# A change to a kernel

A Trainium2 kernel in raw Bass. Each change is traced through the code before it is run; then its result is given, and at the end why.

## The inputs

From the reference program:

~~~python
D_MODEL = 1024
BATCH = 1
SEQ = 256
DEPTH = 1
CONV_A_WIDTH = 512
CONV_A_K = 3
DN_HEADS = 8
DN_DK = 128
DN_DV = 128
DN_CONV_K = 5
CHUNK = 64
DN_QK = DN_HEADS * DN_DK
DN_VW = DN_HEADS * DN_DV
N_BRANCH = 2
D_FF = 2816
N_MOD = 9
EPS = 1e-6
SPLIT_SIZES = (
    CONV_A_WIDTH,
    CONV_A_WIDTH,
    CONV_A_WIDTH,
    2 * DN_QK + DN_VW,
    DN_VW,
    4 * DN_HEADS,
    N_BRANCH * D_MODEL,
)
IN_COLS = sum(SPLIT_SIZES)
SPLIT_OFFSETS = tuple(int(v) for v in np.cumsum(SPLIT_SIZES)[:-1])
DEPTH_2 = 2
N_META = 16
RMS_EPS = 1e-6
D_FF_2 = 4 * D_MODEL
N_EVEN = (DEPTH_2 + 1) // 2
N_ODD = DEPTH_2 // 2
RWKV_HEAD = 64
RWKV_WIDTH = D_MODEL // 2
RWKV_HEADS = RWKV_WIDTH // RWKV_HEAD
DECAY_RANK = 64
ICLR_RANK = 64
GATE_RANK = 128
GN_EPS = RWKV_HEAD * 1e-5
POOL_WIDTH = D_MODEL - RWKV_WIDTH
POOL_WINDOWS = (2, 4, 8, 16)
POOL_GROUPS = len(POOL_WINDOWS)
POOL_GROUP_W = POOL_WIDTH // POOL_GROUPS
EVEN_IN = SHIFT_WIDTH + POOL_WIDTH
DIFF_HEADS = 8
SUBLN_EPS = 1e-5
def setup_inputs(seed=0):
    out = dict(first_inputs(seed))
    for name, value in second_inputs(seed + 1).items():
        if name != "x":
            out[name + "_2"] = value
    return out
def setup_inputs(seed=0):
    import zlib
    import numpy as np
    out = dict(_drawn_inputs(seed))
    spreads = {}
    factors = {'norm_ffn1': 4.367,
     'dn_norm': 35.334,
     'norm_ffn2': 29.41,
     'ev_w_up_2': 2.985,
     'ev_a0_2': 3.246,
     'ev_k_k_2': 102.653,
     'ev_ln_b_2': 3.651,
     'norm_mix': 3.01}
    for name, (base, spread) in spreads.items():
        noise = np.random.default_rng([zlib.crc32(name.encode()), seed]).standard_normal(out[name].shape)
        drawn = base * np.exp(spread * noise) if base else spread * noise
        out[name] = __import__('jax').numpy.asarray(drawn.astype(out[name].dtype))
    for name, factor in factors.items():
        out[name] = (out[name] * factor).astype(out[name].dtype)
    return out
~~~

## The kernel

This version passes the check below. Parts that the changes do not touch are left out, as marked.

~~~python
from contextlib import ExitStack
import numpy as np
import concourse.bass as bass
from concourse import mybir
F32 = mybir.dt.float32
F32R = mybir.dt.float32r
ALU = mybir.AluOpType
ACT = mybir.ActivationFunctionType
AX = mybir.AxisListType
P = 128
D = 1024
DT = D // P
# ... lines 13 to 20 left out
SLAB_K = 8
SLAB_N = 256
# ... lines 23 to 34 left out
def at(i, step, base):
    return base if i is None else i * step + base
# ... lines 37 to 48 left out
class Section:
    def __init__(self, name, pairs, kts, pick, rs=1, taker="dve", ada0=None, flat=False):
        self.name, self.pairs, self.kts, self.pick, self.rs = name, pairs, kts, pick, rs
        self.g = len(kts)
        self.ada0, self.flat = ada0, flat
# ... lines 54 to 60 left out
    def add(self, sec, between=()):
        sec.r0, sec.s0, sec.o0 = len(self.raw), self.s, self.o
        sec.t0 = self.taken[sec.taker]
# ... lines 64 to 74 left out
        self.s += sec.pairs * sec.g
        self.o += sec.pairs
        self.sections.append(sec)
        return sec
def tiles_of(w):
    return w.reshape(-1, P, w.shape[-1]).transpose(1, 0, 2)
def by_cols(name, kts, layer=0, c0=0):
    first = [sum(kts[:g]) for g in range(len(kts))]
    def pick(arrays, n, g):
        w = tiles_of(arrays[name][layer])
        return w[:, first[g]:first[g] + kts[g], c0 + n * SLAB_N:c0 + (n + 1) * SLAB_N]
    return pick
def by_halves(name, n0=0):
    def pick(arrays, n, g):
        w = tiles_of(arrays[name][0])
        half = w.shape[2] // 2
        return np.concatenate([w[:, :, j * half + (n0 + n) * P:j * half + (n0 + n + 1) * P] for j in range(2)], 2)
    return pick
def by_parts(name, firsts):
    def pick(arrays, n, g):
        c0 = firsts[n // 4] + n % 4 * SLAB_N
        return tiles_of(arrays[name][0])[:, :, c0:c0 + SLAB_N]
    return pick
def ada_slabs(arrays, n, g):
    k = ADA_N // SLAB_N
    return tiles_of(arrays["w_ada"][0])[:, SLAB_K // k * (n % k):SLAB_K // k * (n % k + 1), (n // k) * ADA_N:(n // k + 1) * ADA_N]
def by_tiles(name, order):
    def pick(arrays, n, g):
        return tiles_of(arrays[name][0])[:, :, order[n] * SLAB_N:(order[n] + 1) * SLAB_N]
    return pick
EV_ORDER = (6, 2, 3, 0, 1, 4, 5)
NEEDED = P
# ... lines 107 to 112 stand in the diff
Z0 = 3 * CA + 3 * QK
DECAY = float(np.exp(-0.5))
GATE0 = Z0 + QK + 32
def make_plan():
    plan = Plan()
    ada_sec = Section("ada", ADA_SLABS, [8], ada_slabs)
    ada_order = [(ada_sec, m, 0) for m in range(ADA_SLABS)]
    plan.raw += ada_order[:UPFRONT]
    K8 = [8]
    S = {}
    def add(name, pairs, pick, kts=K8, between=(), **kw):
        S[name] = plan.add(Section(name, pairs, kts, pick, **kw), between)
    def w_in(c0):
        return by_cols("w_in", K8, 0, c0)
    add("up1", FF1T, by_halves("w_ffn1_up"), between=ada_order[UPFRONT:UPFRONT + BESIDE_UP], rs=2, ada0=UPFRONT)
    add("down1", 4, by_cols("w_ffn1_down", [8, 8, 6]), [8, 8, 6])
    add("ca_c", 2, w_in(CA), between=ada_order[UPFRONT + BESIDE_UP:ADA_LATE], rs=2, taker="act")
    add("ca_v", 2, w_in(2 * CA))
    add("ca_b", 2, w_in(0))
    add("qkv", 12, by_parts("w_in", [3 * CA + QK, 3 * CA + 2 * QK, 3 * CA]), taker="act", flat=True)
    add("z", 4, w_in(Z0), taker="act")
    add("gates0", 4, w_in(GATE0), taker="act")
    add("gates1", 4, w_in(GATE0 + D), taker="act")
    add("a_out", 4, by_cols("w_a_out", [4]), [4])
    add("b_out", 4, by_cols("w_b_out", K8))
    add("w_out", 4, by_cols("w_out", K8))
    late = ADA_SLABS - ADA_LATE
    add("up2a", late, by_halves("w_ffn2_up"), between=ada_order[ADA_LATE:], rs=2, ada0=ADA_LATE)
    add("up2b", FF1T - late, by_halves("w_ffn2_up", late))
    add("down2", 4, by_cols("w_ffn2_down", [8, 8, 6]), [8, 8, 6])
    add("ev_s", 7, by_tiles("ev_w_in_2", EV_ORDER), taker="act", flat=True)
    add("ev_u", 2, by_cols("ev_w_in_2", K8, 0, SHIFTED * P), taker="act")
# ... lines 145 to 157 left out
    for r, (sec, n, g) in enumerate(plan.raw):
# ... lines 159 to 182 left out
def constants():
    j, i = np.arange(P)[:, None], np.arange(P)[None, :]
    parts = {
        "ones": np.ones((P, P)),
# ... lines 187 to 212 left out
def build(nc, t, plan, S, const_cols, place):
    with ExitStack() as ctx:
# ... lines 215 to 221 left out
        def end_of_stage():
            with nc.Block() as block:
                @block.sync
                def _(sp):
                    nums = sorted(s.num for s in stage_sems)
                    first = nums[0]
                    for a, b in zip(nums, nums[1:] + [None]):
                        if b != a + 1:
                            sp.sem_clear(range(first, a + 1))
                            first = b
# ... lines 232 to 236 left out
        w_hi = sb("w_hi", [P, 2, SLAB_K, SLAB_N], F32R)
# ... lines 238 to 246 left out
        x1_hi, x1_lo = close_tiles(x_hi), close_tiles(x_lo)
        def x_of(L):
            return (x_hi, x_lo) if L == T2 else (x1_hi, x1_lo)
# ... lines 250 to 258 left out
        def const(name, rows=P):
            a, b = place[name]
            return cst[0:rows, a:b]
        ident = const("ident")
# ... lines 263 to 272 left out
        raw_used = sem("raw_used")
# ... lines 274 to 279 left out
        ada_sum = sem("ada_sum")
# ... lines 281 to 333 left out
        def split_hi(act, nxt):
            if nxt is None:
                return
            sec, g, (r, r_at, s, s_at, landed) = nxt
# ... lines 338 to 340 left out
            nc.scalar.activation(w_hi[:, s_at % 2, 0:kt], raw[:, r_at % RING, 0:kt], ACT.Copy).then_inc(hi_done, 1)
        def split_lo(dve, nxt):
            if nxt is None:
                return
            sec, g, (r, r_at, s, s_at, landed) = nxt
            kt = sec.kts[g]
            dve.wait_ge(hi_done, s + 1)
            nc.vector.tensor_tensor(w_lo[:, s_at % 2, 0:kt], raw[:, r_at % RING, 0:kt],
                                    w_hi[:, s_at % 2, 0:kt].bitcast(F32), ALU.subtract).then_inc(raw_used, 1)
# ... lines 350 to 352 left out
            per = sec.g * sec.rs
            return 4 if per == 1 or sec.rs == 2 else 2 if per in (2, 4) else sec.pairs
        def split_hi_ahead(act, sec):
            split_hi(act, following(sec, None, unroll_of(sec), 0, 0, sec.pairs == 1))
        def act_pairs(act, sec, take, peeled=1, ahead=False, whole=True):
            U = unroll_of(sec)
            def body(i, u, last):
                for g in range(sec.g):
                    if not (ahead and i is None and u == 0 and g == 0):
                        split_hi(act, following(sec, i, U, u, g, last))
                    if g == 0 and (i is not None or u):
                        take(i, u - 1, U)
            each_pair(act, sec.pairs, U, body, peeled=peeled)
            if whole:
                take(None, sec.pairs - 1, U)
        def split_lo_ahead(dve, sec):
            split_lo(dve, following(sec, None, unroll_of(sec), 0, 0, sec.pairs == 1))
        def dve_pairs(dve, sec, take, between=None, ahead=False, whole=True):
            U = unroll_of(sec)
            def body(i, u, last):
                for g in range(sec.g):
                    if between:
                        between(i, u, U)
                    if not (ahead and i is None and u == 0 and g == 0):
                        split_lo(dve, following(sec, i, U, u, g, last))
                    if g == 0 and (i is not None or u):
                        take(i, u - 1, U)
            each_pair(dve, sec.pairs, U, body, peeled=1)
            if whole:
                take(None, sec.pairs - 1, U)
        def out_bank(sec, u, j):
            return banks[2 * ((sec.o0 + u) % 2) + j]
        def keep_busy(stationary, moving, times, bank=7):
            for _ in range(times):
                nc.tensor.matmul(banks[bank][:, 0:moving.shape[-1]], stationary, moving, start=True, stop=True)
        def pe_pairs(pe, sec, xh, xl, L, after=None, norm=None, tile_ready=None, U=2, busy=0, begun=()):
            if norm:
                tile_ready = lambda k: norm.wait_tile(pe, k)
            def body(i, u, last):
                pe.wait_ge(took[sec.taker], at(i, U, sec.t0 + u + 1))
                if sec.other is not None and (i is None or u < 2):
                    pe.wait_ge(took["act" if sec.taker == "dve" else "dve"], sec.other + min(u + 1, 2))
                k0 = 0
                for g, kt in enumerate(sec.kts):
                    r, r_at, s, s_at, _ = numbers(sec, i, U, u, g)
                    pe.wait_ge(raw_used, r + 1 + RING)
                    if busy and i is None and u == 0 and g == 0:
                        keep_busy(w_hi[:, s_at % 2, 0, 0:P], w_hi[:, s_at % 2, 1], busy)
                    done = begun if i is None and u == 0 and g == 0 else ()
                    rest = [k for k in range(kt) if k not in done]
                    landing = norm is not None and sec.rs == 1 and i is None and u == 0
                    tiles = [(j, k) for k in range(kt) for j in range(2)] if landing else [(j, k) for j in range(2) for k in rest]
                    for j, k in tiles:
                        out = out_bank(sec, u, j)[:, 0:L]
                        if tile_ready and i is None and u == 0 and j == 0:
                            tile_ready(k0 + k)
                        hi = w_hi[:, s_at % 2, k, j * P:(j + 1) * P]
                        lo = w_lo[:, s_at % 2, k, j * P:(j + 1) * P]
                        start, stop = k0 + k == 0 and not done, g == sec.g - 1 and k == rest[-1]
                        nc.tensor.matmul(out, hi, xh[:, k0 + k, 0:L], start=start, stop=False)
                        nc.tensor.matmul(out, hi, xl[:, k0 + k, 0:L], start=False, stop=False)
                        mm = nc.tensor.matmul(out, lo, xh[:, k0 + k, 0:L], start=False, stop=stop)
                    mm.then_inc(slab_done, 1)
                    k0 += kt
                if after:
                    after(i, u, U)
            each_pair(pe, sec.pairs, U, body, peeled=2 if tile_ready and sec.pairs > 2 else 0)
        def taken(eng, sec, i, u, U):
            eng.wait_ge(took[sec.taker], at(i, U, sec.t0 + u + 3))
        def outputs_ready(eng, sec, i, u, U):
            s = at(i, U * sec.g, sec.s0 + (u + 1) * sec.g - 1)
            eng.wait_ge(slab_done, s + 3)
        acc = sb("acc", [P, 2, ADA_N])
        stat_odd = stat[:, 2:4].rearrange("p a n -> p (a n)")[:, 0:ADA_N]
        ADA_STEPS = SLAB_K - 1
        ada_raw = raw[:].rearrange("p r k n -> p r (k n)").rearrange("p r (k n) -> p r k n", n=ADA_N)
        KA = SLAB // ADA_N
        def dve_ada(dve, blk, b, half, r, r_at, landed, k0=0, k1=KA, odd=stat_odd):
            if k0 == 0:
                dve.wait_ge(raw_full[r_at % RING], landed)
                if not half:
                    dve.wait_ge(ada_sum, blk + 1 + (b is None))
            even = acc[:, b or 0]
            done = blk * ADA_STEPS
# ... lines 437 to 453 left out
        def pe_ada(pe, r, blk, b):
            pe.wait_ge(raw_used, r + 1 + RING)
            for j in range(ADA_N // P):
                mm = nc.tensor.matmul(banks[7][:, 4 * blk + j:4 * blk + j + 1] if isinstance(blk, int)
                                      else banks[7][:, bass.ds(4 * blk + j, 1)],
                                      acc[:, b or 0, j * P:(j + 1) * P], const("ones")[:, 0:1],
# ... lines 460 to 469 left out
        def inverse_root(dve, act_wait, act_done, ms, y, tmp, out, ms_wait=None):
            dve.wait_ge(act_wait, act_done)
            link(dve, "dve", nc.vector.tensor_tensor(tmp, y, y, ALU.mult))
            if ms_wait is not None:
# ... lines 474 to 476 left out
        class Norm:
            def __init__(self, src, L, a_cols, b_cols=None, prep=None, dst=None, add_to=None, folded=False):
# ... lines 479 to 485 left out
                lo_count[0] += DT if dst is None else 0
                hi_count[0] += DT if dst is None and add_to is None else 0
            def square(self, act, u, sq):
                nc.scalar.activation(sq[:, 2 * u:2 * u + 2], self.src[:, 2 * u:2 * u + 2], ACT.Square).then_inc(n_sq, 1)
            def total(self, pe, u, sq):
                if self.folded and u < 3:
                    return
                if self.folded:
                    pe.wait_ge(n_add, self.add0 + 2)
                    for k in (0, 1):
                        nc.tensor.matmul(banks[6][:, 0:self.L], const("ones"), sq[:, k], start=k == 0, stop=False)
                pe.wait_ge(n_sq, 4 * self.q + u + 1)
                for k in (2 * u, 2 * u + 1):
                    mm = nc.tensor.matmul(banks[6][:, 0:self.L], const("ones"), sq[:, k], start=k == 0, stop=k == DT - 1)
# ... lines 500 to 518 left out
            def on_act(self, act, mid=None, between=None, between_at=0):
# ... lines 520 to 524 left out
                if self.dst is None and self.add_to is None:
# ... lines 526 to 530 left out
            def on_dve(self, dve, mid=None):
# ... lines 532 to 536 left out
                for n in range(DT + 2):
                    if n < DT:
                        o = self.dst[:, n] if self.dst is not None else mid[:, n]
# ... lines 540 to 542 left out
                    if k < 0 or self.dst is not None:
                        continue
                    if self.add_to is not None:
# ... lines 546 to 555 left out
        class LateNorm(Norm):
# ... lines 557 to 578 left out
            def one_total(self, pe, sq):
                pe.wait_ge(n_add, self.add0 + 3)
                nc.tensor.matmul(banks[6][:, 0:self.L], const("ones"), sq[:, 0], start=True, stop=True).then_inc(n_sum, 1)
# ... lines 582 to 593 left out
        sq0, odd0 = [], []
# ... lines 595 to 597 left out
        def opening_act(act):
            act.dma_start(cst[:, 0:NEEDED], t["const"][:, 0:NEEDED]).then_inc(need_in, 16)
            act.dma_start(h[:], t["h0"]).then_inc(h_in, 16)
            act.dma_start(cst[:, NEEDED:const_cols], t["const"][:, NEEDED:const_cols]).then_inc(rest_in, 16)
            act.wait_ge(vec_in, 16)
            nc.scalar.activation(c_act[:], col("c", 0, 8), ACT.Silu).then_inc(c_ready, 1)
            act.wait_ge(h_in, 16)
            for u in range(4):
                norm_ffn1.square(act, u, sq0[0])
            norm_ffn1.root_on_act(act)
            split_hi(act, (S["up1"], 0, numbers(S["up1"], None, 0, 0, 0)))
            act.wait_ge(rest_in, 16)
        def opening_dve(dve):
            dve.wait_ge(vec_in, 16)
            dve.wait_ge(c_ready, 1)
            def slab(a):
                blk, half = a // 2, a % 2
                dve_ada(dve, blk, blk % 2, half, a, a, LANDED * (a // RING + 1), odd=odd0[0][:])
            for a in range(UPFRONT - 4):
                slab(a)
            norm_ffn1.root_on_dve(dve)
            for a in range(UPFRONT - 4, UPFRONT):
                slab(a)
            split_lo(dve, (S["up1"], 0, numbers(S["up1"], None, 0, 0, 0)))
            dve_mod(dve, 0, 2 * UPFRONT, UPFRONT // 2)
        def opening_pe(pe):
            pe.sem_inc(slab_done, 2)
            pe.sem_inc(act_took, 2)
            pe.sem_inc(dve_took, 2)
            pe.sem_inc(ada_sum, 2)
            pe.sem_inc(raw_used, RING)
            pe.wait_ge(need_in, 16)
# ... lines 630 to 636 stand in the diff
        TURN = 32
        def joined(x, l, side):
            return x.rearrange("p h (n two b) -> p h n two b", two=2, b=1 << l)[:, :, :, side]
        class Chain:
            def __init__(self, tag):
                self.p_zero, self.p_ready, self.p_done, self.yu_ready, self.y_half, self.y_mid, self.y_done, self.whole_zero, self.whole_diag, self.whole_done = (
                    sem(f"{x}_{tag}") for x in ("p_zero", "p_ready", "p_done", "yu_ready", "y_half", "y_mid", "y_done", "whole_zero", "whole_diag", "whole_done"))
                self.grown = {"p": 0, "y": 0, "yu": 0, "mid": 0, "diag": 0, "whole": 0, "zero": 0, "clear": 0, "half": 0}
        class Inverse:
            def __init__(self, a_t, x, y, prod, whole, nh, C, flip, on, p_banks=(0, 1), y_banks=(4, 5)):
                self.on = on
                grown = on.grown
                self.a_t, self.x, self.y, self.prod, self.whole, self.nh, self.C, self.flip = a_t, x, y, prod, whole, nh, C, flip
                self.p_banks, self.y_banks = [banks[b] for b in p_banks], [banks[b] for b in y_banks]
                self.W = min(QUAD, C)
                self.quads = [slice(q * QUAD, q * QUAD + self.W) for q in range(C // self.W)]
                self.levels = self.W.bit_length() - 1
                self.turns = sum(self.turned(l) for l in range(self.levels))
                self.first = 1 if self.turned(0) else 0
                self.source, self.target = (0, 1) if flip == 0 else (1, 0)
                self.at0 = dict(grown)
                steps = 2 * (self.levels - self.first)
                cross = 2 if len(self.quads) == 2 else 0
                grown["p"] += steps + cross
                grown["yu"] += steps + cross
                grown["mid"] += 2 * self.turns
                grown["y"] += steps + 2
                grown["diag"] += 2
                grown["half"] += 2 * self.first
                grown["whole"] += cross
                grown["zero"] += steps
                grown["clear"] += len(self.quads) - 1
            def nth(self, l, c):
                return 2 * (l - self.first) + c + 1
# ... lines 671 to 706 left out
            def zero(self, eng, on, l):
                a0 = self.at0
                if l == self.first and a0["yu"]:
                    eng.wait_ge(self.on.yu_ready, a0["yu"])
                for c in range(2):
                    if l > self.first:
                        eng.wait_ge(self.on.y_done, a0["y"] + self.nth(l, c))
                    on.memset(self.prod[0:self.C, c, :, 0:self.W], 0.0).then_inc(self.on.p_zero, 1)
            def on_pool(self, pool):
                for l in range(self.first, self.levels):
# ... lines 717 to 742 left out
            def begin(self, dve):
                a0, rows = self.at0, slice(0, self.C)
                eye = const("eyes")[rows, 0:self.W][:, None, :].broadcast_to([self.C, self.nh, self.W])
# ... lines 746 to 748 left out
                if not self.first:
# ... lines 750 to 754 left out
                masks = const("levels").rearrange("p (l f n) -> p l f n", l=LEVELS, f=2)
# ... lines 756 to 767 left out
            def masked(self, dve, l):
                half, a0, rows, b = self.W // 2, self.at0, slice(0, self.C), 1 << l
                masks = const("levels").rearrange("p (l f n) -> p l f n", l=LEVELS, f=2)
# ... lines 771 to 798 left out
        class Quarters:
# ... lines 800 to 807 left out
            def on_pe(self, pe, upto):
                for m in range(self.done["pe"], upto):
                    p, j, k0 = m // 4, m // 2 % 2, 4 * (m % 2)
                    sec, _, (r, r_at, s, s_at, _) = self.slab(p)
# ... lines 812 to 819 left out
                    for k in range(k0, k0 + 4):
                        hi = w_hi[:, s_at % 2, k, j * P:(j + 1) * P]
                        lo = w_lo[:, s_at % 2, k, j * P:(j + 1) * P]
                        nc.tensor.matmul(out, hi, x1_hi[:, k], start=k == 0, stop=False)
                        nc.tensor.matmul(out, hi, x1_lo[:, k], start=False, stop=False)
                        mm = nc.tensor.matmul(out, lo, x1_hi[:, k], start=False, stop=k == 7)
# ... lines 826 to 859 left out
        def swiglu(ups, down, gate, norm, then, first=False):
            first_pair = [sum(x.pairs for x in ups[:n]) for n in range(len(ups))]
# ... lines 862 to 865 left out
            with ExitStack() as c:
# ... lines 867 to 872 left out
                if first:
                    sq0.append(sb("sq0", [P, DT, T1], c=c))
                    odd0.append(sb("odd0", [P, ADA_N], c=c))
                with nc.Block() as block:
                    @block.sync
                    def _(sp):
                        if first:
# ... lines 880 to 882 left out
                    def _(act):
                        def take(up, n0, i, u, U):
                            n, b = at(i, U, n0 + u), (up.o0 + u) % 2
                            outputs_ready(act, up, i, u, U)
                            nc.scalar.activation(act_out[:, b], out_bank(up, u, 0)[:, 0:L], ACT.Silu).then_inc(gated, 1)
                            taken(act, up, i, u, U)
                            nc.scalar.activation(hid_hi[:, bass.ds(n, 1)], hid[:, b:b + 1], ACT.Copy).then_inc(hid_h, 1)
                        if first:
                            opening_act(act)
                        norm.on_act(act, mid, lambda: split_hi_ahead(act, ups[0]), between_at=5 if first else 0)
                        for up, n0 in zip(ups, first_pair):
                            act_pairs(act, up, lambda i, u, U: take(up, n0, i, u, U), ahead=n0 == 0, whole=up is not ups[-1])
                        split_hi_ahead(act, down)
                        take(ups[-1], first_pair[-1], None, ups[-1].pairs - 1, 0)
# ... lines 897 to 902 left out
                    def _(pool):
                        def body(i, u, last):
                            n, b = at(i, 2, u), (ups[0].o0 + u) % 2
# ... lines 906 to 910 left out
                    def _(dve):
                        dve.sem_inc(hid_l, 2)
                        if first:
                            opening_dve(dve)
                        norm.on_dve(dve, mid)
                        def between(i, u, U):
                            blk, half = (ups[0].ada0 + u) // 2, u % 2
                            r_at = ups[0].r0 + 2 * u + 1
                            landed = at(i, LANDED * 2 * U // RING, LANDED * (r_at // RING + 1))
                            dve_ada(dve, at(i, U // 2, blk), blk % 2, half, at(i, 2 * U, r_at), r_at, landed)
                        def take(up, n0, i, u, U):
                            b = (up.o0 + u) % 2
                            dve.wait_ge(gated, at(i, U, n0 + u + 1))
                            dve.wait_ge(hid_l, at(i, U, n0 + u + 1))
                            nc.vector.tensor_tensor(hid[:, b], act_out[:, b], out_bank(up, u, 1)[:, 0:L], ALU.mult).then_inc(dve_took, 1)
                        for up, n0 in zip(ups, first_pair):
                            dve_pairs(dve, up, lambda i, u, U: take(up, n0, i, u, U), between if up.ada0 else None, whole=up is not ups[-1])
                            if up is ups[-1]:
                                split_lo_ahead(dve, down)
                                take(up, n0, None, up.pairs - 1, 0)
                            if up.ada0:
                                dve_mod(dve, 2 * up.ada0, 2 * (up.ada0 + up.pairs), (up.ada0 + up.pairs) // 2)
                        link(dve, "dve", nc.vector.tensor_scalar(gain_col[:], mod[:, 8 * gate:8 * gate + 8], 0.5, None, ALU.mult))
                        def residual(i, u, U):
                            then.fold(dve, u, sq)
                            outputs_ready(dve, down, i, u, U)
                            for j in range(2):
                                k = 2 * u + j
                                ins = nc.vector.scalar_tensor_tensor(
                                    out=h1[:, k], in0=out_bank(down, u, j)[:, 0:L], scalar=gain_col[:, k:k + 1], in1=h1[:, k],
                                    op0=ALU.mult, op1=ALU.add)
                            ins.then_inc(dve_took, 1)
                        dve_pairs(dve, down, residual, ahead=True)
                    @block.tensor
                    def _(pe):
                        def after(i, u, U):
                            blk = (ups[0].ada0 + u) // 2
                            if u % 2:
                                pe_ada(pe, at(i, 2 * U, ups[0].r0 + 2 * u + 1), at(i, U // 2, blk), blk % 2)
# ... lines 950 to 956 stand in the diff
        norm_mix = Norm(h1, T1, *modulation("norm_mix", 3, 4), folded=True)
        swiglu([S["up1"]], S["down1"], 2, norm_ffn1, norm_mix, first=True)
        mix = ExitStack()
        ya_hi = sb("ya_hi", [P, CA // P, T1], F32R, mix)
        ya_lo = sb("ya_lo", [P, CA // P, T1], F32R, mix)
        o_sum = sb("o_sum", [P, HEADS, T1], c=mix)
        q_t = sb("q_t", [P, HEADS, T1], c=mix)
        gdn = ExitStack()
        kv_t = sb("kv_t", [P, 2 * HEADS, T1], c=gdn)
        beta = sb("beta", [P, 2, 2, HEADS], c=gdn)
        g_log = sb("g_log", [P, 2, 2, HEADS], c=gdn)
        g_cum = sb("g_cum", [P, 2, 2, HEADS], c=gdn)
        g_end = sb("g_end", [P, 2, 2, HEADS], c=gdn)
        g_exp = sb("g_exp", [P, 2, 2, HEADS], c=gdn)
        k_root = sb("k_root", [P, 6, 2, HEADS], c=gdn)
        beta_k = sb("beta_k", [P, 2, 2, HEADS], c=gdn)
        k_end = sb("k_end", [P, 2, HEADS, P], c=gdn)
        v_rows = sb("v_rows", [P, 2, HEADS, P], c=gdn)
        def heads4(bank):
            return bank[:].rearrange("p (h n) -> p h n", h=4)
        rows_flat = lambda x: x.rearrange("p c h n -> p (c h n)")
        mid_m = rows_flat(k_end[:]).rearrange("p (a n) -> p a n", a=DT)
        cac = v_rows[:, 0].rearrange("p h n -> p (h n)").rearrange("p (a n) -> p a n", a=CA // P)
        conv = ExitStack()
        PAD1 = T1 + 2
        cav = sb("cav", [P, CA // P, PAD1], c=conv)
        ya = sb("ya", [P, CA // P, T1], c=conv)
        PAD5 = T1 + 4
        win = sb("win", [P, 2, 2, PAD5], c=conv)
        wsum = sb("wsum", [P, 2, 2, T1], c=conv)
        k_sq = sb("k_sq", [P, 2, 2, T1], c=conv)
        w_ba = sb("w_ba", [P, DT, 32], c=conv)
# ... lines 989 to 1015 left out
        def decay_rows(pe, d, q, bank):
            c, hh = quarter(q)
            for k in range(4):
                g = g_log[:, c, d, hh + k:hh + k + 1].broadcast_to([P, P])
                mm = nc.tensor.matmul(column(bank, k), g, const(("upto", "from")[d]), start=True, stop=True)
# ... lines 1021 to 1023 left out
        with nc.Block() as block:
# ... lines 1025 to 1209 left out
            def _(pe):
# ... lines 1211 to 1213 left out
                pe_pairs(pe, S["ca_c"], x1_hi, x1_lo, T1, last_modulation, norm_mix, U=4, busy=FIRST_BUSY)
                pe.wait_ge(ba_hi_done, 2)
                out = banks[6][0:32, 0:T1]
                for k in range(DT):
                    nc.tensor.matmul(out, w_ba_hi[:, k], x1_hi[:, k], start=k == 0, stop=False)
                    nc.tensor.matmul(out, w_ba_hi[:, k], x1_lo[:, k], start=False, stop=False)
                    nc.tensor.matmul(out, w_ba_lo[:, k], x1_hi[:, k], start=False, stop=k == DT - 1)
                nc.tensor.matmul(banks[6][:, 256:288], const("ones")[0:1], heads_row[:].rearrange("p a b c -> p (a b c)"),
# ... lines 1222 to 1228 left out
                pe_pairs(pe, S["ca_v"], x1_hi, x1_lo, T1, ba_to_rows)
                pe_pairs(pe, S["ca_b"], x1_hi, x1_lo, T1)
                def beside(i, n, U):
                    if n == 1:
                        pe.wait_ge(g_ready, 1)
                        for d, name in enumerate(("upto", "from")):
                            for c in range(2):
                                nc.tensor.matmul(banks[6][:, 16 * d + 8 * c:16 * d + 8 * c + 8], const(name), g_log[:, c, d], start=True, stop=True)
                                mm = nc.tensor.matmul(banks[6][:, 32 + 16 * d + 8 * c:40 + 16 * d + 8 * c], const("ones"), g_log[:, c, d], start=True, stop=True)
                        mm.then_inc(cum_ready, 1)
                    m = n - 2
                    if m in KEYS:
                        pe.wait_ge(k_squared, m + 1)
                        for c in range(2):
                            for j in range(2):
                                at0 = 8 * c + 2 * m + j
                                mm = nc.tensor.matmul(banks[7][:, at0:at0 + 1], k_sq[:, m % 2, j, c * P:(c + 1) * P], const("ones")[:, 0:1], start=True, stop=True)
# ... lines 1246 to 1255 left out
                pe_pairs(pe, S["qkv"], x1_hi, x1_lo, T1, beside, U=12)
# ... lines 1257 to 1279 left out
        with nc.Block() as block:
# ... lines 1281 to 1465 left out
            def _(dve):
                def decay_exponent(d, q):
                    c, hh = quarter(q)
                    dve.wait_ge(gb_ready, 4 * d + q + 1)
                    for k in range(4):
                        ins = nc.vector.scalar_tensor_tensor(
                            out=dec[d][:, c, hh + k], in0=column(banks[6 + q % 2], k), scalar=g_cum[:, d, c, hh + k:hh + k + 1],
                            in1=const(("neg_upto", "neg_from")[d]), op0=ALU.subtract, op1=ALU.add)
# ... lines 1474 to 1588 left out
        with nc.Block() as block:
# ... lines 1590 to 1596 left out
            def _(act):
# ... lines 1598 to 1634 left out
                def high(i, u, U):
                    act.wait_ge(m_done, u + 1)
                    nc.scalar.activation(x1_hi[:, 2 * u:2 * u + 2], merged[:, 2 * u:2 * u + 2], ACT.Copy).then_inc(m_h, 1)
# ... lines 1638 to 1643 left out
            def _(pe):
                def head_sums(i, n, U):
# ... lines 1646 to 1649 left out
                    nc.tensor.matmul(out, const("ones"), osq[:, 2 * (n % 2):2 * (n % 2) + 2], start=True, stop=False)
                    nc.tensor.matmul(out, const("ones"), qsq[:, 2 * (n % 2):2 * (n % 2) + 2], start=False, stop=True).then_inc(on_sum, 1)
                pe_pairs(pe, S["gates1"], x1_hi, x1_lo, T1, head_sums)
                pe_pairs(pe, S["a_out"], ya_hi, ya_lo, T1)
                pe_pairs(pe, S["b_out"], yb_hi, yb_lo, T1, tile_ready=lambda k: pe.wait_ge(yb_l, k // 4 + 1))
                pe_pairs(pe, S["w_out"], x1_hi, x1_lo, T1, lambda i, u, U: norm_ffn2.total(pe, u - 1, sq_f) if u else None,
                         tile_ready=lambda k: pe.wait_ge(m_l, k // 2 + 1))
                norm_ffn2.total(pe, 3, sq_f)
            @block.vector
            def _(dve):
# ... lines 1660 to 1693 left out
                def gated_b(i, u, U):
# ... lines 1695 to 1703 left out
                    nc.vector.tensor_tensor(x1_lo[:, 2 * u:2 * u + 2], merged[:, 2 * u:2 * u + 2], x1_hi[:, 2 * u:2 * u + 2].bitcast(F32), ALU.subtract).then_inc(m_l, 1)
# ... lines 1705 to 1718 left out
        class BothNorms(Norm):
# ... lines 1720 to 1730 left out
            def total(self, pe, u, sq):
                if u == 0:
                    pe.wait_ge(self.n_sq2, 1)
                    for k in range(DT):
                        nc.tensor.matmul(banks[5][:, 0:META], const("ones"), self.sq_meta[:, k], start=k == 0, stop=k == DT - 1)
# ... lines 1736 to 1738 left out
                for k in (0, 1):
                    nc.tensor.matmul(banks[6][:, 0:T1], const("ones"), sq[:, k], start=k == 0, stop=False)
                for k in (0, 1):
                    nc.tensor.matmul(banks[5][:, META:T2], const("ones"), self.sq_both[:, k], start=k == 0, stop=False)
                pe.wait_ge(n_sq, 4 * self.q + 4)
                for k in (6, 7):
                    mm = nc.tensor.matmul(banks[6][:, 0:T1], const("ones"), sq[:, k], start=False, stop=k == DT - 1)
                mm.then_inc(n_sum, 1)
                pe.wait_ge(self.n_sq2, 5)
                for k in (6, 7):
                    nc.tensor.matmul(banks[5][:, META:T2], const("ones"), self.sq_both[:, k], start=False, stop=k == DT - 1)
# ... lines 1750 to 1817 left out
        with nc.Block() as block:
# ... lines 1819 to 1824 left out
            def _(act):
                def copy(sec, u, first):
                    outputs_ready(act, sec, None, u, 0)
                    for j in range(2):
                        ins = nc.scalar.activation(ys[:, first + j], out_bank(sec, u, j)[:, 0:T2], ACT.Copy)
# ... lines 1830 to 1937 left out
            def _(pe):
                def beside(i, n, U):
                    for k in range(RW):
# ... lines 1941 to 1952 left out
                        if n == 5:
                            pe.wait_ge(q["g_out"], k + 1)
                            pe.wait_ge(q["kk_sq"], 1)
                            nc.tensor.matmul(out, const("halves"), e1[:, k], start=True, stop=True).then_inc(q["kk_sum"], 1)
                def beside_u(i, n, U):
# ... lines 1958 to 1965 left out
                    else:
                        pe.wait_ge(q["bon"], 1)
                        for k in range(RW):
                            if k < 3:
                                pe.wait_ge(q["vr_out"], k + 1)
                            nc.tensor.matmul(banks[4 + k][:, 0:T2], const("halves"), bonus[:, k], start=True, stop=True).then_inc(q["bon_mm"], 1)
                pe_pairs(pe, S["ev_s"], x_hi, x_lo, T2, beside, norm_in, U=7, busy=FIRST_BUSY)
                pe_pairs(pe, S["ev_u"], x_hi, x_lo, T2, beside_u)
# ... lines 1974 to 2014 left out
        with nc.Block() as block:
# ... lines 2016 to 2019 left out
            def _(pe):
# ... lines 2021 to 2048 left out
                def begin_out(tiles):
                    sec = S["ev_out"]
                    r, _, _, s_at, _ = numbers(sec, None, 0, 0, 0)
# ... lines 2052 to 2054 left out
                    for j, k in tiles:
                        out = out_bank(sec, 0, j)[:, 0:T2]
                        hi = w_hi[:, s_at % 2, k, j * P:(j + 1) * P]
                        lo = w_lo[:, s_at % 2, k, j * P:(j + 1) * P]
# ... lines 2059 to 2061 left out
                def end_sums(n, x):
                    nc.tensor.matmul(banks[7][:, 64 * n:64 * (n + 1)], const("halves"), x, start=True, stop=True).then_inc(m["e_sum"], 1)
# ... lines 2064 to 2128 left out
                def idle_slab(bank, times):
                    s = S["ev_out"].s0 % 2
                    keep_busy(w_hi[:, s, 0, 0:P], w_hi[:, s, 1], times, bank)
# ... lines 2132 to 2247 left out
            def _(dve):
                def later(l):
                    x, c = LATER[l]
                    dst, mask = ((ak_t, "before"), (rb_t, "upto"), (rk_t, "upto"))[x - 1]
                    for par in range(2):
                        dve.wait_ge(m["gr"], 4 + 2 * l + par + 1)
                        nc.vector.tensor_tensor(dst[:, par, RW * c:RW * c + RW], heads4(banks[6 + par]),
                                                const(mask)[:, None, :].broadcast_to([P, RW, P]), ALU.mult).then_inc(m["gr_out"], 1)
# ... lines 2256 to 2337 left out
                for par in range(2):
                    tails = [banks[par][0:TAIL, x * RW * TAIL:(x + 1) * RW * TAIL].rearrange("p (k n) -> p k n", k=RW) for x in range(4)]
                    for x, (dst, mask) in enumerate(((ak_t2, "before"), (rb_t2, "upto"), (rk_t2, "upto")), 1):
                        nc.vector.tensor_tensor(dst[:, par], tails[x], const(mask)[0:TAIL, 0:TAIL][:, None, :].broadcast_to([TAIL, RW, TAIL]), ALU.mult)
# ... lines 2342 to 2416 left out
        def plain(sec, xh, xl, dst, before=None, norm=None, then=None, L=T2, store=None, begun=()):
            late_then = isinstance(then, LateNorm)
            with ExitStack() as c, nc.Block() as block:
                uid[0] += 1
                tile = lambda name, n=L: sb(f"{name}{uid[0]}", [P, DT, n], c=c)
                mid = tile("mid", before.L if before else L) if before or norm else None
                sq = tile("sq") if norm else None
                @block.sync
                def _(sp):
                    load_to(sp, sec.r0 + sec.pairs * sec.g + RING)
                    if store:
                        store(sp, norm)
                @block.scalar
                def _(act):
                    if before:
                        before.on_act(act, mid, lambda: split_hi_ahead(act, sec))
                    def take(i, u, U):
                        outputs_ready(act, sec, i, u, U)
                        for j in range(2):
                            d = dst[:, 2 * u + j] if i is None else dst[:, bass.ds(i * (2 * U) + (2 * u + j), 1)]
                            b = out_bank(sec, u, j)
                            ins = nc.scalar.activation(d, b[:, 0:L] if i is None else b[:, None, 0:L], ACT.Copy)
                        ins.then_inc(act_took, 1)
                        if norm:
                            taken(act, sec, None, u, 0)
                            norm.square(act, u, sq)
                    act_pairs(act, sec, take, ahead=before is not None)
                    if norm:
                        norm.on_act(act)
                    if late_then:
                        split_hi_ahead(act, order[order.index(sec) + 1])
                    elif then:
                        for u in range(4):
                            norm.wait_tile(act, 2 * u + 1)
                            then.square(act, u, sq)
                @block.vector
                def _(dve):
                    if before:
                        before.on_dve(dve, mid)
                    dve_pairs(dve, sec, lambda i, u, U: norm.fold(dve, u, sq) if norm else None)
                    if norm:
                        norm.on_dve(dve, mid)
                @block.tensor
                def _(pe):
                    pe_pairs(pe, sec, xh, xl, L, (lambda i, u, U: norm.total(pe, u - 1, sq) if u else None) if norm else None, before, busy=FIRST_BUSY if before else 0, begun=begun)
                    if norm:
                        norm.total(pe, 3, sq)
                    if then:
                        keep_busy(xh[:, 0, 0:P], xh[:, 1, 0:T1], GAP_BUSY + (LATE_BUSY if late_then else 0))
# ... lines 2466 to 2468 left out
        def mixer_out(sec, layer, tag, hs, L, xh=x_hi, xl=x_lo, begun=()):
            with ExitStack() as c:
                out = sb(f"mixed{tag}", [P, DT, L], c=c)
                norm, then = Norm(out, L, g_row(layer, 1), add_to=hs, folded=True), LateNorm(hs, L, g_row(layer, 2))
                plain(sec, xh, xl, out, norm=norm, then=then, L=L, begun=begun)
            return then
        def mlp(up, down, layer, before, make_then, hs, L, store=None):
# ... lines 2476 to 2479 left out
            norm = Norm(out, L, g_row(layer, 3), add_to=hs, folded=True)
            then = make_then()
            with ExitStack() as c:
# ... lines 2483 to 2488 left out
                with nc.Block() as block:
                    @block.sync
                    def _(sp):
                        load_to(sp, down.r0 + down.pairs * down.g + RING)
                        if store:
                            store(sp, norm)
                    @block.scalar
                    def _(act):
                        def take(i, u, U):
                            b, n = u % 2, at(i, U, u)
                            outputs_ready(act, up, i, u, U)
                            for j in range(2):
                                ins = nc.scalar.activation(relu[:, b, j], out_bank(up, u, j)[:, 0:L], ACT.Relu)
                            ins.then_inc(act_took, 1)
                            taken(act, up, i, u, U)
# ... lines 2504 to 2507 left out
                            if i is None and u == 14:
# ... lines 2509 to 2511 left out
                        act_pairs(act, up, take, ahead=True, whole=False)
                        split_hi_ahead(act, down)
                        take(None, up.pairs - 1, 1)
                        def square(i, u, U):
                            taken(act, down, None, u, 0)
                            norm.square(act, u, squares)
                        act_pairs(act, down, square, ahead=True)
                        norm.on_act(act)
                        if then:
                            for u in range(4):
                                norm.wait_tile(act, 2 * u + 1)
                                then.square(act, u, squares)
                    @block.vector
                    def _(dve):
                        dve.sem_inc(s_lo, 2)
                        before.on_dve(dve)
                        def low_part(i, u, U):
# ... lines 2529 to 2531 left out
                            if i is None and u == 14:
                                before.squared_on_dve(dve, rr[:])
                        def add_squares(i, u, U):
                            if i is None and u == 13:
                                before.add_squares(dve, squares, 0)
                            if i is None and u == 14:
                                before.add_squares(dve, squares, 1)
                                before.add_squares(dve, squares, 2)
                        dve_pairs(dve, up, low_part, add_squares, whole=False)
                        split_lo_ahead(dve, down)
                        low_part(None, up.pairs - 1, 1)
                        def scaled(i, u, U):
                            norm.fold(dve, u, squares)
# ... lines 2545 to 2549 left out
                        norm.on_dve(dve, mid)
                    @block.tensor
                    def _(pe):
                        def one_total(i, u, U):
                            if i is None and u == 14:
                                before.one_total(pe, squares)
                        pe_pairs(pe, up, *x_of(L), L, one_total, norm=before)
                        pe_pairs(pe, down, hid_hi, hid_lo, L, tile_ready=lambda k: pe.wait_ge(s_lo, 2 + k // 2 + 1))
                        norm.total(pe, 3, squares)
                        if then:
                            keep_busy(hid_hi[:, 0, 0:P], hid_hi[:, 1, 0:T1], GAP_BUSY)
# ... lines 2561 to 2564 left out
        before_mlp = mixer_out(S["ev_out"], 0, "0", h, T2, begun=POOL_TILES)
# ... lines 2566 to 2623 left out
        with nc.Block() as block:
# ... lines 2625 to 2630 left out
            def _(pe):
                def quarter(m):
                    p, j, k0 = m // 4, m // 2 % 2, 4 * (m % 2)
                    sec, _, (r, r_at, s, s_at, _) = slab(p)
                    cols = kept(p % 3)
                    if m % 4 == 0:
                        pe.wait_ge(raw_used, r + 1 + RING)
                        if p == 0:
                            keep_busy(w_hi[:, s_at % 2, 0, 0:P], w_hi[:, s_at % 2, 1], FIRST_BUSY)
# ... lines 2640 to 2645 left out
                    for k in range(k0, k0 + 4):
                        if p == 0 and j == 0:
                            before_attention.wait_tile(pe, k)
                        hi = w_hi[:, s_at % 2, k, j * P:(j + 1) * P]
                        lo = w_lo[:, s_at % 2, k, j * P:(j + 1) * P]
# ... lines 2651 to 2713 left out
                def group_sum(g):
# ... lines 2715 to 2722 left out
                    nc.tensor.matmul(sum_bank(g)[:].rearrange("p (j n) -> p j n", j=2), const("ones"), asq[:], start=True, stop=True).then_inc(b_["sum"], 1)
                def begin_out():
                    sec, _, (r, r_at, s_n, s_at, _) = slab(12)
                    pe.wait_ge(raw_used, r + 1 + RING)
                    pe.wait_ge(u_["exp"], UNITS)
                    for j in range(2):
                        out = out_bank(sec, 0, j)[:, 0:T1]
                        for k in range(OUT_BEGUN):
                            pe.wait_ge(b_["lo"], k // 2 + 1)
                            hi = w_hi[:, s_at % 2, k, j * P:(j + 1) * P]
                            lo = w_lo[:, s_at % 2, k, j * P:(j + 1) * P]
# ... lines 2734 to 2736 left out
                for s in slots:
                    first, i, g = 3 * (s + 4), s % 4, s // 4 + 1
                    if s < STREAMED:
                        quarter(first)
# ... lines 2741 to 2744 left out
                    if STREAMED < s < UNITS + 2:
                        keep_busy(w_hi[:, woven[11].s0 % 2, 0, 0:P], w_hi[:, woven[11].s0 % 2, 1], TAIL_BUSY, 1)
                    if s < STREAMED:
                        quarter(first + 1)
# ... lines 2749 to 2752 left out
                    if s < STREAMED:
                        quarter(first + 2)
# ... lines 2755 to 2762 left out
                    if s == -1:
                        pe.wait_ge(a["lam_x"], 2)
                        nc.tensor.matmul(banks[6][:, 0:1], const("ones")[0:1], lam_s[0:1, 3:4], start=True, stop=True).then_inc(a["lam_mm"], 1)
            @block.vector
            def _(dve):
# ... lines 2768 to 2790 left out
                def unit(n):
                    now, before = 0 <= n < UNITS, 0 <= n - 1 < UNITS
                    if now:
# ... lines 2794 to 2797 left out
                        for comp in range(2):
                            diag = two[comp][0:C, META + qt * P:META + qt * P + C]
                            ins = nc.vector.tensor_tensor(diag, diag, const("neg_from")[0:C, 0:C], ALU.add)
# ... lines 2801 to 2812 left out
                    if before:
# ... lines 2814 to 2819 left out
                        first = mark("dve", nc.vector.tensor_scalar(attn[0:C1, b1, 0:K1], prob[0:C1, b1, 0, 0:K1], m_[:, 6:7], None, ALU.mult))
                    if before:
                        dve.wait_ge(step["dve"], max(first, weight))
# ... lines 2823 to 2946 left out
        def store(sp, norm):
            for k in range(DT):
                norm.wait_tile(sp, k)
# ... lines 2950 to 2954 left out
def kernel(**inputs):
# ... lines 2956 to 2961 left out
    plan, S = make_plan()
# ... lines 2963 to 2966 left out
    arrays = {
# ... lines 2968 to 2975 left out
        "const": const_np,
# ... lines 2977 to 2985 left out
~~~

## The check

Each version is built for the chip and then run in the instruction-level simulator with its race detector on. The run must end, and the outputs must be finite and agree with the reference within bounds. A version can fail by a data race, a semaphore race, a deadlock, NaN or inf, wrong values, a read of memory that it has not written, or a refusal by the build. The simulator fills memory that was never written with NaN and refuses most reads of bytes that still belong to an earlier tile.

## Change 1, to the kernel above

~~~diff
--- before.py
+++ after.py
@@ -107,6 +107,7 @@
 GAP_BUSY, LATE_BUSY, FIRST_BUSY, TAIL_BUSY = 40, 32, 20, 8
 LEVEL_BUSY, STEP_BUSY, END_BUSY = 12, 8, 24
 X_BEFORE = 112
+OPEN_BUSY = (4, 6, 8, 6, 2)
 ADA_SLABS, UPFRONT, BESIDE_UP, BESIDE_CA = 36, 8, FF1T, 2
 ADA_IN_MIX = (UPFRONT + BESIDE_UP) // 2
 ADA_LATE = UPFRONT + BESIDE_UP + BESIDE_CA
@@ -630,7 +631,9 @@
             for u in range(4):
                 norm_ffn1.total(pe, u, sq0[0])
             for blk in range(UPFRONT // 2):
+                keep_busy(const("ones"), sq0[0][:, blk], OPEN_BUSY[blk], 5)
                 pe_ada(pe, 2 * blk + 1, blk, blk % 2)
+            keep_busy(const("ones"), sq0[0][:, 0], OPEN_BUSY[-1], 5)
         stage_sems.clear()
         uid = [0]
         QUAD = P // 2
@@ -950,7 +953,7 @@
                         if first:
                             opening_pe(pe)
                         for up in ups:
-                            pe_pairs(pe, up, x1_hi, x1_lo, L, after if up.ada0 else None, norm if up is ups[0] else None, U=4 if up.ada0 else 2)
+                            pe_pairs(pe, up, x1_hi, x1_lo, L, after if up.ada0 else None, norm if up is ups[0] else None, U=4 if up.ada0 else 2, busy=10 if first else 0)
                         pe_pairs(pe, down, hid_hi, hid_lo, L, lambda i, u, U: then.total(pe, u - 1, sq) if u else None,
                                  tile_ready=lambda k: pe.wait_ge(hid_l, k + 3))
                         then.total(pe, 3, sq)
~~~

### Trace

1. The diff, hunk by hunk.
 - Constants: `OPEN_BUSY = (4, 6, 8, 6, 2)`, five counts, new name.
 - `opening_pe`: before each of the `UPFRONT // 2` = 4 `pe_ada` calls, filler matmuls with stationary `const("ones")` and moving `sq0[0][:, blk]` go to bank 5; two more follow at the end. No semaphore is touched.
 - `swiglu`: the first `pe_pairs` over `up1` gets `busy=10`. Through `keep_busy` it reads `w_hi` slot `s_at % 2` and writes the default `bank=7`.

2. Operands of the second hunk. `OPEN_BUSY[blk]` runs over 0..3, and `[-1]` is 2, so indexing holds. `sq0` is `[P, DT, T1]`, so `sq0[0][:, blk]` is 128 by T1. The pairing with `const("ones")` is the one `total` already issues: `nc.tensor.matmul(banks[6][:, 0:self.L], const("ones"), sq[:, k], ...)`. Output goes to PSUM within one bank, as the Trainium skill's PSUM page requires of a matmul.

3. Is `sq0` written before these reads? `total` for u = 0..3 runs `pe.wait_ge(n_sq, 4 * self.q + u + 1)` on the same queue first, so all eight tiles, written by `norm_ffn1.square`, have landed. The ones are covered by `pe.wait_ge(need_in, 16)`, since `NEEDED = P` loads the first 128 columns and `total` reads the same operand. A later write to `sq0` is not seen in the printed lines; the residual fold takes `sq`.

4. Does bank 5 hold anything live? In this stage `out_bank` gives `2 * ((o0 + u) % 2) + j`, banks 0..3; norm sums use 6, ada sums use 7. Bank 5 has no printed reader here, and its later users begin with `start=True`. The second hunk stands on what is shown.

5. Third hunk: what does bank 7 hold when the filler runs? `pe_ada` writes `banks[7][:, 4 * blk + j:4 * blk + j + 1]`. For blk 0..3 that is columns 0..15, the column sums of the modulation. The consumer is `dve_mod(dve, 0, 2 * UPFRONT, UPFRONT // 2)`: modulation columns 0..16 after 4 blocks. Its body is left out, but these sums have no other home than bank 7 in the printed code, so it must read them there.

6. What lets the filler start? In `pe_pairs`, trip i = None, u = 0, g = 0, the PE waits are:
 - `took["dve"]` at `t0 + 1`, met by `pe.sem_inc(dve_took, 2)`, since `up1` is the first taken section (t0 = 0);
 - `pe.wait_ge(raw_used, r + 1 + RING)`, with r = `up1`'s r0 = 8, so 9 + RING.
 `opening_pe` seeds RING; the eight upfront slabs account for 8; `split_lo` of `up1` adds the ninth by `.then_inc(raw_used, 1)`. Hence the filler is released by completion of `split_lo`.

7. Where is `dve_mod` relative to that? `opening_dve` ends with `split_lo(dve, (S["up1"], ...))` and then `dve_mod(...)`. The read of bank 7 is therefore issued after the very instruction that releases the PE. Could the norm wait close it? `tile_ready(k0 + k)` comes inside the `for j, k in tiles` loop, after `if busy and ...: keep_busy(...)`. `norm.on_dve` follows `dve_mod` on the vector queue, so `wait_tile` orders the ordinary matmuls, yet it is too late for the ten fillers.

8. Effect. Each filler has moving width `SLAB_N` = 256, so it writes `banks[7][:, 0:256]` on all 128 partitions with `start=True`, covering columns 0..15. The PSUM page says a TensorE write and a VectorE read on the same bank and quadrant must be kept apart by a semaphore; no arbitration exists. Nothing orders the fillers with `dve_mod`: if they go first, the sums are also replaced by products of weights.

9. Do the other `busy` users show that bank 7 is safe? `ca_c` uses `FIRST_BUSY`, but it stands in a later block, after this stage's `dve_mod` calls. Here the columns are still unread, so the case differs. Later `pe_ada` calls for blocks 4 onward write columns 16 and up after the fillers on the same PE queue, hence unharmed.

10. Weighing: the bank 5 fillers close on `n_sq` and `need_in`. The bank 7 fillers are unordered with the vector read of columns 0..15 on every schedule; no wait stands between them. The detector should report the PSUM conflict first, before the damaged modulation reaches an output. Forecast: a data race on bank 7.

Verdict before the run: it fails with a data race (chance of passing: 4 in 100).

### Result

The version failed with a data race.

~~~text
PsumBankConflict: PSUM bank conflict (core 0): PE WRITE(bank7) and the earlier DVE READ(bank7) both use PSUM bank 7, partitions 0-31, and nothing orders them: the earlier instruction is DVE instruction #41 and engine PE is only synchronized with DVE instructions through #40.
Prior Instruction I-477 : DVE TensorTensor wait:S[ada_sum]>=6 out=[dt.float32@mod_set:[[72, 128], [1, 16]]] in=[dt.float32@bank7_set:[[512, 128], [1, 16]], dt.float32@vec_set:[[384, 128], [1, 16]]] op=AluOpType.add  update:S[dve_step]++1
Current Instruction I-788 :  PE Matmult wait:S[raw_used]>=13 out=[dt.float32@bank7_set:[[512, 128], [1, 256]]] in=[dt.float32r@w_hi_set+256:[[4096, 128], [1, 256]], dt.float32r@w_hi_set:[[4096, 128], [1, 128]]] start_tensor_calc=True stop_tensor_calc=True tile_size=(128, 128) tile_position=(0, 0) 
~~~

## Why change 1 failed

Another version passed the same check. Against the failing version:

~~~diff
--- before.py
+++ after.py
@@ -386,7 +386,7 @@
         def keep_busy(stationary, moving, times, bank=7):
             for _ in range(times):
                 nc.tensor.matmul(banks[bank][:, 0:moving.shape[-1]], stationary, moving, start=True, stop=True)
-        def pe_pairs(pe, sec, xh, xl, L, after=None, norm=None, tile_ready=None, U=2, busy=0, begun=()):
+        def pe_pairs(pe, sec, xh, xl, L, after=None, norm=None, tile_ready=None, U=2, busy=0, begun=(), busy_bank=7):
             if norm:
                 tile_ready = lambda k: norm.wait_tile(pe, k)
             def body(i, u, last):
@@ -398,7 +398,7 @@
                     r, r_at, s, s_at, _ = numbers(sec, i, U, u, g)
                     pe.wait_ge(raw_used, r + 1 + RING)
                     if busy and i is None and u == 0 and g == 0:
-                        keep_busy(w_hi[:, s_at % 2, 0, 0:P], w_hi[:, s_at % 2, 1], busy)
+                        keep_busy(w_hi[:, s_at % 2, 0, 0:P], w_hi[:, s_at % 2, 1], busy, busy_bank)
                     done = begun if i is None and u == 0 and g == 0 else ()
                     rest = [k for k in range(kt) if k not in done]
                     landing = norm is not None and sec.rs == 1 and i is None and u == 0
@@ -953,7 +953,7 @@
                         if first:
                             opening_pe(pe)
                         for up in ups:
-                            pe_pairs(pe, up, x1_hi, x1_lo, L, after if up.ada0 else None, norm if up is ups[0] else None, U=4 if up.ada0 else 2, busy=10 if first else 0)
+                            pe_pairs(pe, up, x1_hi, x1_lo, L, after if up.ada0 else None, norm if up is ups[0] else None, U=4 if up.ada0 else 2, busy=10 if first else 0, busy_bank=5)
                         pe_pairs(pe, down, hid_hi, hid_lo, L, lambda i, u, U: then.total(pe, u - 1, sq) if u else None,
                                  tile_ready=lambda k: pe.wait_ge(hid_l, k + 3))
                         then.total(pe, 3, sq)
~~~

The third hunk gives `up1` `busy=10`, and `keep_busy` defaults to `bank=7`. `opening_dve` issues `split_lo(dve, (S["up1"], ...))` and then `dve_mod(dve, 0, 2 * UPFRONT, UPFRONT // 2)`. `split_lo` ends in `.then_inc(raw_used, 1)`, the increment that the PE awaits in `pe.wait_ge(raw_used, r + 1 + RING)`. With r = 8 and the printed 13, RING is 4. The PE is thus ordered through DVE #40, likely that subtract, while nothing orders it after #41 (I-477), which reads 16 columns of bank 7. I-788 writes 256 columns there.

In the passing kernel `busy` was 0 here. The first matmul then stood behind `tile_ready(k0 + k)`; `norm.on_dve`, issued after `dve_mod`, likely feeds that wait, whose body is left out.

All three hunks of the repair pass `busy_bank=5` down to `keep_busy`. No printed line of this stage reads bank 5, so the conflict is cured, not hidden.

The deciding rule, from the Trainium skill's PSUM page and enforced by the detector, is that two engines on one bank and quadrant need a semaphore between them. By that page an overlap of the two on a chip raises a `PSUM_COLLISION` error and gives mostly wrong reads (not run). Fillers that ran first would replace the modulation sums.

The trace in hindsight. The forecast was right, and by the real cause. Steps 6 and 7 decided it: `raw_used` is raised by `split_lo`, and `dve_mod` is the next vector work. Recounted, 8 + 1 + 4 gives the printed 13, four blocks of four columns give the 16 columns read, and the filler's 256 columns match.



Step 5 inferred the body of `dve_mod` from its call; the message confirms a read of 16 columns of bank 7. Step 7 relied on the unseen body of `wait_tile`. Step 9's account of `ca_c` rests on left-out lines, though other versions with that filler pass. The bank 5 fillers of step 4 remain in the passing version, so the check has no objection to them.

To carry over. When filler matmuls are placed before the norm wait of a section, find which instruction releases them and whether the vector queue still has a read of the filler's PSUM bank issued after that instruction.
